# A change to a kernel

A Trainium2 kernel in raw Bass. Each change is traced through the code before it is run; then its result is given, and at the end why.

## The inputs

From the reference program:

~~~python
D_MODEL = 1024
BATCH = 1
SEQ = 512
DEPTH = 1
CHUNK = 64
MAX_STREAM_CHUNKS = 64
POOL_WINDOWS = (2, 4, 8, 16)
POOL_GROUPS = len(POOL_WINDOWS)
D_POOL = D_MODEL // 2
POOL_GW = D_POOL // POOL_GROUPS
D_CONV = D_MODEL // 2
CONV_WIDTH = 31
N_HEADS = 8
QK_NOPE = 64
QK_ROPE = 32
V_HEAD = 64
Q_LORA = 384
KV_LORA = 256
ROPE_THETA = 10000.0
Q_BLOCK = 128
N_BRANCH = 3
OFF_CONV = D_POOL
OFF_Q = OFF_CONV + 2 * D_CONV
OFF_KV = OFF_Q + Q_LORA
OFF_KR = OFF_KV + KV_LORA
OFF_GATE = OFF_KR + QK_ROPE
D_IN = OFF_GATE + N_BRANCH * D_MODEL
IN_SPLITS = (OFF_CONV, OFF_Q, OFF_KV, OFF_KR, OFF_GATE)
N_EXPERTS = 16
N_GROUPS = 4
EXPERTS_PER_GROUP = N_EXPERTS // N_GROUPS
TOPK_GROUPS = 1
TOP_K = 2
D_EXPERT = 512
MOE_BLOCK = 128
D_PLE = 256
DEEPNORM_ALPHA = (2 * DEPTH) ** 0.25
DEEPNORM_BETA = (8 * DEPTH) ** -0.25
LN_EPS = 1e-5
RMS_EPS = 1e-6
DEPTH_2 = 2
N_EVEN = (DEPTH_2 + 1) // 2
N_ODD = DEPTH_2 // 2
ALPHA = (2 * DEPTH_2) ** 0.25
BETA = (8 * DEPTH_2) ** -0.25
def setup_inputs(seed=0):
    out = dict(first_inputs(seed))
    for name, value in second_inputs(seed + 1).items():
        if name != "x":
            out[name + "_2"] = value
    return out
def setup_inputs(seed=0):
    import zlib
    import numpy as np
    out = dict(_drawn_inputs(seed))
    spreads = {}
    factors = {'conv_ln_b': 3.173,
     'q_norm_g': 5.097,
     'kv_norm_g': 4.255,
     'ssm_conv_b_2': 8.0,
     'ssm_d_2': 3.714,
     'ssm_norm_g_2': 8.0,
     'ffn_conv_b_2': 8.0}
    for name, (base, spread) in spreads.items():
        noise = np.random.default_rng([zlib.crc32(name.encode()), seed]).standard_normal(out[name].shape)
        drawn = base * np.exp(spread * noise) if base else spread * noise
        out[name] = jnp.asarray(drawn.astype(out[name].dtype))
    for name, factor in factors.items():
        out[name] = (out[name] * factor).astype(out[name].dtype)
    return out
~~~

## The kernel

This version passes the check below. Parts that the changes do not touch are left out, as marked.

~~~python
from contextlib import ExitStack
import numpy as np
import concourse.bass as bass
from concourse import mybir
F32 = mybir.dt.float32
I32 = mybir.dt.int32
ALU = mybir.AluOpType
ACT = mybir.ActivationFunctionType
AX = mybir.AxisListType
P = 128
S = 512
D = 1024
C8 = D // P
NT = S // P
NS = 4
SLAB = 8
# ... lines 17 to 22 left out
NB = (NEEDED + 1) // 2 * 2 + 2
# ... lines 24 to 43 left out
def starts(rows, k):
    out, at = {}, 0
# ... lines 46 to 51 left out
A0, _ = starts(AUX, 1)
# ... lines 53 to 67 left out
ES = 12
# ... lines 69 to 92 left out
def build(nc, w_stream, x, p, positions, par, cst, sel16, x_tok, y_slots, out):
    with ExitStack() as ctx:
        def sb(name, cols, dt=F32):
            return ctx.enter_context(nc.sbuf_tensor(name, [P, cols], dt))
        def sem(name):
            return ctx.enter_context(nc.semaphore(name))
        ring = sb("ring", NS * SLAB * P)
        Xt, Rt, SQt = sb("X", C8 * S), sb("R", C8 * S), sb("SQ", C8 * S)
        X, R, SQ = (t[:, :].rearrange("p (c s) -> p c s", s=S) for t in (Xt, Rt, SQt))
# ... lines 102 to 106 left out
        bank = [ctx.enter_context(nc.psum_tensor(f"bank{i}", [P, S], F32)) for i in range(8)]
# ... lines 108 to 112 left out
        e_mout, e_aout = [sem(f"e_mout{i}") for i in range(4)], [sem(f"e_aout{i}") for i in range(4)]
        m_full, a_full = sem("m_full"), sem("a_full")
# ... lines 115 to 127 left out
        merged = sem("merged")
# ... lines 129 to 134 left out
        xg_loaded, yo_sent = [sem(f"xg_loaded{n}") for n in range(2)], [sem(f"yo_sent{n}") for n in range(2)]
# ... lines 136 to 154 left out
        def ar(at, n, w=S, rows=slice(0, P)):
# ... lines 156 to 161 left out
        PW = ar(_m["PW"], 2, 528)
        CQ, CKV, KT = ar(_m["CQ"], 3), ar(_m["CKV"], 2), ar(_m["KT"], 2)
        KR, COS, SIN = (arena[:, _m[n]:_m[n] + S] for n in ("KR", "COS", "SIN"))
        RT, MSG, MG = ar(_m["RT"], 2), ar(_m["SG"], 2), ar(_m["MG"], 8)
        H0 = TAPS - 1
        XG, XST, YO = ar(_o["XG"], 2, D), ar(_o["XST"], 2 * C8, P), ar(_o["YO"], 2, D)
        SGB, ACTB, ACTT = (arena[:, _o[n]:_o[n] + S] for n in ("SGB", "ACTB", "ACTT"))
        PG, XTK, YG, MT = ar(_o["PG"], 8), ar(_o["XTK"], 4, D), ar(_o["YG"], 2 * NT, D), ar(_o["MT"], 4, D)
# ... lines 170 to 190 left out
        LAST = 3
        def gate_tile(b):
            return 4 * b - 2 if b else 0
        def down_tile(b, last=False):
            return 4 * b + (2 if last else 4)
# ... lines 196 to 201 left out
        def down_slab(b, last=False):
            return 12 * b + (8 if last else 16)
        ERING = arena[:, _o["MT"]:_o["MT"] + ES * SLAB * P]
# ... lines 205 to 212 left out
        DT, DTE, ACS, TK = (arena[:, _s[n]:_s[n] + S] for n in ("DTV", "DTE", "ACS", "TK"))
# ... lines 214 to 256 left out
        def pair_block(slab, q, k):
            at = ((slab + q // 2) % NS) * SLAB * P + (4 * (q % 2) + k) * P
# ... lines 259 to 279 left out
        def norm(name, c, src, dst, g, b, eps, fn=ACT.Identity, sq=SQ):
            NORMS[name] = dict(c=c, src=src, dst=dst, g=g, b=b, eps=eps, fn=fn, ln=b is not None, sq=sq, **total)
            total["centred"] += c if b is not None else 0
# ... lines 283 to 285 left out
        norm("qrms", 3, CQ, CQ, "q_norm_g", None, "rms_eps", sq=R)
        norm("kvrms", 2, CKV, CKV, "kv_norm_g", None, "rms_eps", sq=R[:, 4:8])
        norm("convln", 4, ZB[:, 8:12], ZB[:, 8:12], "conv_ln_g", "conv_ln_b", "ln_eps", ACT.Silu,
             sq=ar(_m["KH"] + 2048, 4))
        norm("grms0", 4, YY[:, 8:12], YY[:, 8:12], "ssm_norm_g", None, "ln_eps", sq=ZS)
        norm("grms1", 4, YY[:, 12:16], YY[:, 12:16], "ssm_norm_g", None, "ln_eps")
        RNORM = {name: dict(index=n, first=T0[stage] + {"sout": 4, "down0": -4, "down1": -4}.get(stage, 0), alpha=alpha)
                 for n, (name, stage, alpha) in enumerate((
                     ("ln1", "wout", ALPHA1), ("lnm0", "sout", ALPHA2), ("lnf0", "down0", ALPHA2),
# ... lines 295 to 300 left out
        def r_tile(name, m, h):
            return RNORM[name]["first"] + (m if m < 4 else m + 4 * h)
# ... lines 303 to 308 left out
        def norm_done(name, k=None):
            return NORMS[name]["scaled"] + (NORMS[name]["c"] if k is None else k + 1)
        def pg_tile(m, h=0):
            return T0["pg"] + m if m < 6 else T0["ple"] + 6 * h + m - 2
# ... lines 313 to 320 left out
        LN = {"ln_in": dict(index=0, src=X), "ln2": dict(index=1, src=R)}
# ... lines 322 to 328 left out
        def m_read(eng, t, i=None, per=0):
            eng.wait_ge(m_out[t % 4], lin(i, per // 4, t // 4 + 1))
        def a_read(eng, t, i=None, per=0):
            eng.wait_ge(a_out[t % 4], lin(i, per // 4, t // 4 + 1))
# ... lines 333 to 335 left out
            eng.wait_ge(e_afull, lin(i, 8, t + 1))
        def em_read(eng, t, i=None):
            eng.wait_ge(e_mout[t % 4], lin(i, 2, t // 4 + 1))
        def ea_read(eng, t, i=None):
# ... lines 340 to 345 stand in the diff
        def _(sp):
            for h in range(2):
                sp.dma_start(X[:, :, HALF[h]], x[:, HALF[h]].rearrange("(c p) s -> p c s", p=P))\
                    .then_inc(x_loaded[h], 16)
# ... lines 350 to 353 left out
            def load(slab, row, i=None, per=0):
                if slab >= NS:
                    sp.wait_ge(slab_used, lin(i, per, slab - NS + 1))
                src = w_stream[row] if isinstance(row, int) else w_stream[bass.ds(row, 1)].rearrange("o p n -> p (o n)")
                sp.dma_start(ring[:, (slab % NS) * SLAB * P:(slab % NS + 1) * SLAB * P], src)\
                    .then_inc(slab_full[slab % NS], 16)
            def run(first, last, back):
                rounds = (last - first) // NS
                with sp.Fori(0, rounds) as i:
                    for slab in range(first, first + NS):
                        load(slab, i * NS + (slab - back), i, NS)
                for slab in range(first + rounds * NS, last):
# ... lines 366 to 371 left out
            def expert(b, i=None, k=0):
                col = BEI[0:1, b:b + 1] if i is None else BEI[0:1, bass.ds(i * 2 + k, 1)]
                return sp.value_load(col, min_val=0, max_val=EXPERTS - 1)
            def loads(e, slab0, n, row0, i=None):
                for j in range(n):
# ... lines 377 to 380 left out
                    sp.dma_start(ERING[:, (slab % ES) * SLAB * P:(slab % ES + 1) * SLAB * P],
                                 w_stream[bass.ds(row, 1)].rearrange("o p n -> p (o n)"))\
                        .then_inc(e_full[slab % ES], 16)
            rounds = rounds_to_run(sp)
# ... lines 385 to 391 left out
            with sp.Fori(0, rounds) as i:
# ... lines 393 to 395 left out
            loads(expert(LAST, rounds, LAST), down_slab(LAST, True), 4, 8, rounds)
# ... lines 397 to 403 left out
        def _(pe):
            st = dict(n=0, b=0, pending=False)
            def weights(width=1, i=None, per=0):
# ... lines 407 to 410 left out
                at = ((st["n"] % NS) * SLAB + st["b"]) * P
                st["b"] += width
                if st["b"] == SLAB:
                    st["b"], st["n"] = 0, st["n"] + 1
                return ring[:, at:at + width * P]
            def signal(ins, final=None):
                if final is not None:
                    ins.then_inc(final, 1)
# ... lines 419 to 425 stand in the diff
                    w = weights(1, i, per_s)
                    if norm:
# ... lines 428 to 437 stand in the diff
                    body(i)
                assert st["n"] == n0 + slabs and st["b"] == 0
                st["n"] = n0 + slabs * rounds
            def stats(name, waits=(), between=None):
# ... lines 442 to 445 left out
                if n["ln"]:
# ... lines 447 to 453 left out
                    if between:
                        between()
# ... lines 456 to 462 left out
            def provisional_mean(name):
# ... lines 464 to 467 left out
                else:
                    m_read(pe, r_tile(name, 0, 0))
                pe.matmul(abank(t)[:, :], mean_p, R[:, 0], start=True, stop=True).then_inc(a_full, 1)
            def half_mean(name, h):
                t = A0[f"{name}_{h}"]
                if t >= 4:
                    a_read(pe, t - 4)
                pe.wait_ge(half_summed, 2 * LN[name]["index"] + h + 1)
                for n in range(2):
                    mm = pe.matmul(abank(t)[:, 0:H], mean_d, half_sums(h)[:, n], start=(n == 0),
                                   stop=(n == 1 and name == "ln_in"))
                if name == "ln2":
                    a_read(pe, t - 1)
                    for n in range(2):
                        mm = pe.matmul(abank(t)[:, 0:H], mean_d, R[:, 6 + n, HALF[h]], start=False, stop=(n == 1))
                mm.then_inc(a_full, 1)
            def half_mean_square(name, h):
                t = A0[f"{name}_{h}"] + 1
                if t >= 4:
                    a_read(pe, t - 4)
                pe.wait_ge(half_squared, 8 * LN[name]["index"] + 4 * h + 4)
                for n in range(2):
                    pe.matmul(abank(t)[:, 0:H], mean_d, SQ[:, 6 + n, HALF[h]], start=(n == 0), stop=False)
                pe.wait_ge(half_squares, 2 * LN[name]["index"] + h + 1)
                for n in range(2):
                    mm = pe.matmul(abank(t)[:, 0:H], mean_d, SQ[:, n, HALF[h]], start=False, stop=(n == 1))
                mm.then_inc(a_full, 1)
            def r_stats(name, h):
                t = A0[name] + 1 + 2 * h
                a_read(pe, t - 4)
                pe.wait_ge(r_sums, 2 * RNORM[name]["index"] + h + 1)
                pe.matmul(abank(t)[:, 0:H], mean_d, SUM[:, HALF[h]], start=True, stop=False)
                m_read(pe, r_tile(name, 7, h))
                pe.matmul(abank(t)[:, 0:H], mean_d, R[:, 7, HALF[h]], start=False, stop=True).then_inc(a_full, 1)
                a_read(pe, t - 3)
                pe.matmul(abank(t + 1)[:, 0:H], mean_d, SUMSQ[:, HALF[h]], start=True, stop=False)
                pe.wait_ge(r_squared, r_square(name, 7, h))
                pe.matmul(abank(t + 1)[:, 0:H], mean_d, square_of(7)[:, HALF[h]], start=False, stop=True)\
                    .then_inc(a_full, 1)
            def last_tiles(name, rhs, free=None):
                for h in range(2):
# ... lines 509 to 524 stand in the diff
            def four_by_halves(t0, name, between):
                n0 = st["n"]
                for h in range(2):
                    for j in range(4):
                        t, slab = t0 + j, n0 + j
                        if h == 0:
                            if t >= 4:
                                m_read(pe, t - 4)
                            pe.wait_ge(slab_full[slab % NS], 16 * (slab // NS + 1))
                        for k in range(C8):
                            if j == 0:
                                pe.wait_ge(*done(name, h, k))
                            at = ((slab % NS) * SLAB + k) * P
                            mm = pe.matmul(mbank(t)[:, HALF[h]], ring[:, at:at + P], X[:, k, HALF[h]],
# ... lines 539 to 543 left out
                        if (h, j) in between:
                            between[h, j]()
                st["n"] += 4
            def attention(name, first, second, third=None, fourth=None):
                a = ATT[name]
                K = a["K"]
                def scores(h, i=None):
                    pe.wait_ge(att_q, lin(i, 2, a["h0"] + h + 1))
                    for n in range(NT):
                        q, t = NT - 1 - n, T0[name] + 4 * h + n
                        m_read(pe, t - 4, i, 8)
                        k = a["KH"][0:K, h, 0:(q + 1) * P] if i is None else \
                            one(a["KH"][0:K, bass.ds(i * 2 + h, 1), 0:(q + 1) * P])
# ... lines 557 to 568 left out
                def values(h, i=None):
# ... lines 570 to 573 left out
                    for n, blocks in enumerate((((0, 0, 0), (1, 1, 512)),
                                                ((0, 2, 256), (1, 2, 640), (2, 2, 896), (3, 3, 1152)))):
                        t = values_tile(name, h, n)
                        for k, q, at in blocks:
                            cols = (2 * n + 2 - q) * P
                            for e in range(2):
                                mm = pe.matmul(abank(t)[64 * e:64 * e + 64, H - cols:H], a["VB"][:, 4 * e + k, :],
                                               a["PTS"][e][:, at:at + cols], start=(k == 0), stop=(k == 2 * n + 1))
# ... lines 582 to 606 left out
            def products_of(stage, norm, between=None):
# ... lines 608 to 626 left out
                def eight_products():
                    for h in range(2):
                        for n in range(4):
# ... lines 630 to 635 left out
                            for k in range(C8):
                                if n == 0:
                                    pe.wait_ge(*done(norm, h, k))
# ... lines 639 to 647 left out
                def begin(p, i, first=False):
# ... lines 649 to 658 left out
                def product(p, out, w, v, start, used=0, normed=False, between=None):
                    for n, k in enumerate(chunk_pairs(p)):
                        if normed:
                            pe.wait_ge(*done(norm, 0, 2 * k))
# ... lines 663 to 697 left out
            def seven_products(stage, norm, between):
                eight_products, begin, pair = products_of(stage, norm, between)
                eight_products()
                if stage in ("s_in", "fqk"):
                    if stage == "s_in":
                        sixteen_rows("dt", "w_dt")
                    else:
                        sixteen_rows("f", "w_f")
                    for p in range(2, PAIRS[stage]):
                        pair(p, None, p == 2)
                else:
                    pair(2, None, True)
                    pair(3, None)
                    with pe.Fori(2, FT // 2) as i:
                        pair(0, i)
                        pair(1, i)
                st["n"] += 2 * PAIRS[stage]
            Xr = [X[:, k] for k in range(C8)]
            pe.wait_ge(constants_loaded, 16)
            half_mean("ln_in", 0)
            half_mean_square("ln_in", 0)
            half_mean("ln_in", 1)
            four_by_halves(T0["in"], "ln_in", {(0, 1): lambda: half_mean_square("ln_in", 1)})
            tile(T0["in"] + 4, Xr)
# ... lines 722 to 729 left out
            for n in range(8):
                if n < 4:
                    st_tile_free(pe, "in", n)
                tile(T0["uq"] + n, [CQ[:, k] for k in range(3)], norm="qrms" if n == 0 else None)
            for n in range(4):
                tile(T0["uk"] + n, [CKV[:, k] for k in range(2)], norm="kvrms" if n == 0 else None)
# ... lines 736 to 752 left out
            eight_gates, begin_gates, pair_of_gates = products_of("gates", "ln_in")
# ... lines 754 to 765 left out
            for p in range(12):
                pair_of_gates(p, None, p == 0, p == 0)
                st["n"] += 2
                if p == 7:
                    stats("convln", [(merged, 1)], lambda: projections(7))
# ... lines 771 to 777 stand in the diff
                    a_read(pe, t - 4)
                for k in range(C8):
                    if q in (0, 2):
                        pe.wait_ge(*done("ln1", q // 2, k))
# ... lines 782 to 785 left out
            def x_by_token():
                for q in range(NT):
                    for half in range(2):
                        t = A0["xtok1"] + 2 * q + half
# ... lines 790 to 794 left out
            def stats_and_route():
                r_stats("ln1", 1)
# ... lines 797 to 802 left out
            def count():
                t = A0["count"]
# ... lines 805 to 814 left out
            def slot_table():
                t = A0["slots"]
                a_read(pe, t - 4)
                pe.wait_ge(slots_split, 9)
                for g in range(2 * NT):
                    mm = pe.matmul(abank(t)[:, 0:NB], LANE[:, g], INBLK[:, g], start=(g == 0), stop=(g == 2 * NT - 1))
# ... lines 821 to 828 stand in the diff
                for k, w_ in enumerate(lhs):
                    slab = slab0 + k // 2
# ... lines 831 to 837 stand in the diff
            def x_transposes(b, i=None):
                pe.wait_ge(xg_loaded[b % 2], lin(i, 16, 16 * (b // 2 + 1)))
                for n in range(3):
                    t = xt_tile(b) + n
                    if t >= 4:
                        ea_read(pe, t - 4, i)
                    for j in range(3 * n, min(3 * n + 3, C8)):
                        tr = pe.transpose(abank(t)[:, (j - 3 * n) * P:(j - 3 * n + 1) * P],
                                          XG[:, b % 2, j * P:(j + 1) * P], ident)
                    tr.then_inc(e_afull, 1)
            def act_transposes(b, i=None):
                t = actt_tile(b)
                em_read(pe, gate_tile(b) + 1, i)
                ea_read(pe, t - 4, i)
                for j in range(4):
                    tr = pe.transpose(abank(t)[:, j * P:(j + 1) * P], ACTB[:, j * P:(j + 1) * P], ident)
# ... lines 854 to 859 left out
            def down(b, i=None, last=False):
                ea_read(pe, actt_tile(b), i)
                for half in range(2):
                    wide(down_tile(b, last) + half, [ACTT[:, k * P:(k + 1) * P] for k in range(4)],
                         down_slab(b, last) + 2 * half, i)
            def block_of_slots(b, i=None):
                up(b, 0, i)
                act_transposes(b - 1, i)
# ... lines 868 to 881 stand in the diff
            block_of_slots(2)
            block_of_slots(3)
            rounds = rounds_to_run(pe)
            with pe.Fori(0, rounds) as i:
                block_of_slots(4, i)
# ... lines 887 to 896 stand in the diff
                p_chunks = [PLE[:, k] for k in range(2)]
                for j in range(6):
                    t = T0["ple"] + 4 + 6 * h + j
                    slab, block = (n0 + j, 0) if j < 2 else (n0 + 2, 2 * (j - 2))
                    m_read(pe, t - 4)
                    if h == 0 and block == 0:
                        pe.wait_ge(slab_full[slab % NS], 16 * (slab // NS + 1))
                    chunks = Xr if j < 2 else p_chunks
                    for k, v in enumerate(chunks):
                        at = ((slab % NS) * SLAB + block + k) * P
                        mm = pe.matmul(mbank(t)[:, 0:H], ring[:, at:at + P], v[:, HALF[h]],
# ... lines 908 to 917 stand in the diff
                for j in range(4):
                    t = A0[f"mout{h}"] + j
                    a_read(pe, t - 4)
                    for n in range(4):
# ... lines 922 to 926 left out
            ple_half(1, lambda: half_mean("ln2", 0))
            st["n"] += 3
            token_transposes(1)
            def sixteen_rows(name, w):
                t = A0[name]
                a_read(pe, t - 4)
                for k in range(C8):
# ... lines 934 to 941 stand in the diff
                    n, k = at // C8, at % C8
                    t = T0["sout"] + n
                    if k == 0 and n < 4:
                        st_tile_free(pe, "s_in", n)
                    elif k == 0:
                        m_read(pe, t - 4)
                    mm = pe.matmul(mbank(t)[:, :], weights(1), YY[:, k], start=(k == 0), stop=(n < 4 and k == C8 - 1))
                    signal(mm, m_full if n < 4 and k == C8 - 1 else None)
                first_done[0] += count
# ... lines 951 to 1096 left out
        def _(act):
# ... lines 1098 to 1171 left out
            def attention(name, early):
# ... lines 1173 to 1183 left out
                def transposed(h, n, i=None):
                    t, at, w = transposed_tile(name, h, n), (0, 512, 896)[n], (512, 384, 384)[n]
                    a_ready(act, t, i, 8)
                    act.activation(a["PTS"][h % 2][:, at:at + w], abank(t)[:, 0:w], ACT.Copy).then_inc(a_out[t % 4], 1)
                def output(h, n, i=None):
# ... lines 1189 to 1191 left out
                    act.activation(o, abank(t)[:, 0:H], ACT.Copy).then_inc(a_out[t % 4], 1)
# ... lines 1193 to 1230 left out
            def copies(stage, p, i=None):
                a, e, b, c = (st_bank(stage, n)[:, 0:H] for n in range(4))
                act.wait_ge(st_prod, st_at("prod", stage, p, 1, i))
                act.activation(b, a, ACT.Copy).then_inc(st_copy, 1)
                act.wait_ge(st_prod, st_at("prod", stage, p, 2, i))
                act.activation(PROD[stage], e, ACT.Copy).then_inc(st_copy, 1)
# ... lines 1237 to 1239 left out
                act.activation(c, b, ACT.Copy).then_inc(st_copy, 1)
# ... lines 1241 to 1261 left out
            act.activation(UP[:, 3, 16:16 + S], mbank(t)[:, :], ACT.Copy).then_inc(m_out[t % 4], 1)
# ... lines 1263 to 1286 left out
            def split_heads(dst, t, j, scale):
                m_ready(act, t)
                act.activation(dst[0:64, 2 * j], mbank(t)[0:64, :], ACT.Copy, scale=scale).then_inc(act_step, 1)
                act.activation(dst[0:64, 2 * j + 1], mbank(t)[64:128, :], ACT.Copy, scale=scale)\
# ... lines 1291 to 1295 left out
            def latent_values():
                for k in range(4):
                    t = A0["uv"] + k
                    a_ready(act, t)
                    act.activation(ATT["att"]["V"][:, k], abank(t)[:, :], ACT.Copy).then_inc(a_out[t % 4], 1)
# ... lines 1301 to 1307 left out
                act.dma_start(y_slots[LEAST:NB].rearrange("b p (c s) -> p b c s", s=S),
# ... lines 1309 to 1311 left out
            def gate_outputs(p):
# ... lines 1313 to 1316 left out
                outputs("gates", p, GS[:, g], GS[:, g + 1], fn=ACT.Sigmoid, bias1=bias[0], bias2=bias[1])
                act.wait_ge(st_sum, st_at("sum", "gates", p, 2))
                act.activation(GS[:, g + 1, H:S], GS[:, g + 1, H:S], ACT.Sigmoid, bias=bias[1]).then_inc(gate_done, 1)
            for p in range(12):
                if p == 8:
                    squares("convln")
                    normalise("convln", lambda: copies("gates", 8))
                else:
                    copies("gates", p)
                gate_outputs(p)
            residual_norm("ln1")
# ... lines 1328 to 1330 left out
            for q in range(NT):
                for half in range(2):
                    t = A0["xtok1"] + 2 * q + half
                    a_ready(act, t)
                    act.activation(XTK[:, q, half * S:(half + 1) * S], abank(t)[:, :], ACT.Copy)\
                        .then_inc(a_out[t % 4], 1)
            for n in range(4, 8):
                a_read(act, A0["xtok1"] + n)
            act.dma_start(x_tok.rearrange("(q p) d -> p q d", p=P), XTK).then_inc(xtok_sent, 16)
            def ple_gate(m, h=0):
                t, cs = pg_tile(m, h), HALF[h] if m >= 6 else slice(0, S)
                m_ready(act, t)
                act.activation(PG[:, m, cs], mbank(t)[:, 0:cs.stop - cs.start], ACT.Sigmoid).then_inc(m_out[t % 4], 1)
            for m in range(6):
                ple_gate(m)
            def silu(b, i=None):
                t = gate_tile(b)
# ... lines 1348 to 1367 stand in the diff
            silu(2)
            finish(1)
            silu(3)
            finish(2)
            rounds = rounds_to_run(act)
            with act.Fori(0, rounds) as i:
                silu(4, i)
                finish(3, i)
# ... lines 1376 to 1381 stand in the diff
            half_square("ln2", 0)
            ple_gate(7, 1)
            half_deviation("ln2", 0)
            half_scale_and_shift("ln2", 0)
            half_square("ln2", 1)
            half_deviation("ln2", 1)
            half_scale_and_shift("ln2", 1)
            def log1p_in(b, src_tile, bias):
# ... lines 1390 to 1392 left out
                act.activation(b[0:16, 5], abank(t)[64:80, :], ACT.Copy).then_inc(a_out[t % 4], 1)
# ... lines 1394 to 1399 left out
            def to_ends():
                act.wait_ge(dte, 1)
                for c in range(NT):
                    last = ACS[0:16, (c + 1) * P - 1:(c + 1) * P]
                    ins = act.activation(DTE[0:16, c * P:(c + 1) * P], ACS[0:16, c * P:(c + 1) * P], ACT.Exp,
                                         bias=last, scale=-1.0)
                ins.then_inc(a_neg, 1)
            def xbc_silu(t):
                act.wait_ge(xbc_conv, 4 + t + 1)
                act.activation(XBC[:, t], XA[:, t % 4], ACT.Silu, bias=pc("ssm_conv_b", t)).then_inc(xbc_done, 1)
            def z_silu(m):
                act.wait_ge(st_sum, st_at("sum", "s_in", 18 + m, 2))
                act.activation(ZS[:, 2 * m + 1, H:S], ZS[:, 2 * m + 1, H:S], ACT.Silu)
            act.activation(stat[0:16, 50:51], pc("a_log", 0, slice(0, 16)), ACT.Exp).then_inc(a_neg, 1)
            for n in range(4):
                act.wait_ge(st_prod, ST["s_in"]["prod"] + n + 1)
                act.activation((IN1, IN2)[n % 2][:, n // 2], st_bank("s_in", n)[:, :], ACT.Copy).then_inc(st_out, 1)
            for q in range(2, 12):
                copies("s_in", q)
# ... lines 1419 to 1426 left out
                free = (sc_in, q - 1) if q >= 2 else None
                outputs("s_in", q, IN1[:, q % 2], IN2[:, q % 2], free1=free, free2=free)
            for q in range(6):
                copies("s_in", 12 + q)
# ... lines 1431 to 1434 left out
                free = (xbc_conv, 4 + 2 * max(q - 1, 0))
                outputs("s_in", 12 + q, XP[:, n, 3:3 + S], XP[:, n + 1, 3:3 + S], free1=free, free2=free)
            for m in range(4):
                copies("s_in", 18 + m)
# ... lines 1439 to 1447 left out
            act.activation(TK[:, 0:192], abank(t)[:, 0:192], ACT.Copy).then_inc(a_out[t % 4], 1)
            for g in range(2):
                t = A0["btok"] + g
                a_ready(act, t)
                act.activation(BT[:, g], abank(t)[:, :], ACT.Copy).then_inc(a_out[t % 4], 1)
            for g in range(2):
                t = A0["cb"] + g
                a_ready(act, t)
                act.activation(CBS[:, g], abank(t)[:, :], ACT.Copy).then_inc(a_out[t % 4], 1)
            for n in range(6):
                t = A0["state"] + n
                a_ready(act, t)
                act.activation(SQ[:, n], abank(t)[:, :], ACT.Copy).then_inc(a_out[t % 4], 1)
# ... lines 1461 to 1477 left out
            def ffn(layer, after):
                stage = f"up{layer}"
                def silu(p, i):
                    k = 2 * ((p + 1) % 2) + 1
                    act.wait_ge(ffn_conv, lin(i, 4, 48 * layer + 4 + 2 * p))
                    act.activation(TF[:, k], TF[:, k], ACT.Silu).then_inc(ffn_silu, 1)
# ... lines 1484 to 1490 left out
                for n in range(4):
                    act.wait_ge(st_prod, ST[stage]["prod"] + n + 1)
                    act.activation(FP[:, n, 2:2 + S], st_bank(stage, n)[:, :], ACT.Copy).then_inc(st_out, 1)
# ... lines 1494 to 1502 left out
                act.activation(TF[:, 3], TF[:, 3], ACT.Silu).then_inc(ffn_silu, 1)
# ... lines 1504 to 1538 left out
            for q in range(NT):
                t = T0["fv"] + q
                m_ready(act, t)
                act.activation(ATT["fatt"]["V"][:, q, 0:S], mbank(t)[:, :], ACT.Copy).then_inc(m_out[t % 4], 1)
            def more_values():
                for q in range(NT):
                    t = A0["fv"] + q
                    a_ready(act, t)
                    act.activation(ATT["fatt"]["V"][:, q, S:2 * S], abank(t)[:, :], ACT.Copy).then_inc(a_out[t % 4], 1)
# ... lines 1548 to 1551 left out
        def _(dve):
            step = Count(dve_step)
            def sync():
                dve.wait_ge(dve_step, step.now())
            def norm_dve(name, between=None):
                n = NORMS[name]
                t = A0[name]
                if n["ln"]:
# ... lines 1560 to 1566 left out
                    dve.engine_nop().then_inc(a_out[t % 4], 1)
# ... lines 1568 to 1622 left out
            def sums_of_weights(stage, p, i=None):
                first, each = STAGE_SLABS[stage]
                slab = first + each * p
                def blocks(q, n=1):
                    at = ((slab + q // 2) % NS) * SLAB * P + (q % 2) * S
# ... lines 1628 to 1664 left out
            def sums_of_inputs(stage, norm):
                t0 = ST[stage]["inputs"]
                lo, hi = XE[:, :, :, 0:H], XE[:, :, :, H:S]
                dve.wait_ge(*done(norm, 1, 6))
                dve.tensor_tensor(TS[:, 0], lo[:, :, 0], hi[:, :, 0], ALU.subtract).then_inc(st_inputs, 1)
                dve.wait_ge(*done(norm, 1, 7))
# ... lines 1671 to 1676 left out
            def residual_norm(name, last_gate=None):
# ... lines 1678 to 1713 left out
                def variance(h):
# ... lines 1715 to 1719 left out
                    dve.engine_nop().then_inc(a_out[t % 4], 1)
# ... lines 1721 to 1737 left out
                def centre_tile(m, ready):
                    dve.tensor_tensor(R[:, m], R[:, m], abank(t0)[:, :], ALU.subtract).then_inc(ready, 1)
# ... lines 1740 to 1837 left out
            def half_centre(name, h):
# ... lines 1839 to 1844 left out
                dve.engine_nop().then_inc(a_out[t % 4], 1)
# ... lines 1846 to 1922 left out
            for k in range(2):
# ... lines 1924 to 1927 left out
                dve.engine_nop().then_inc(m_out[t % 4], 1)
# ... lines 1929 to 1958 left out
            def pool_mix(g):
# ... lines 1960 to 1967 left out
                for r in range(g + 1):
                    w = 1 << r
                    lo += w
                    dst = PW[:, r % 2]
# ... lines 1972 to 1988 left out
            for r in range(2):
# ... lines 1990 to 1996 left out
                m_read(dve, t)
                m_read(dve, t + 1)
# ... lines 1999 to 2005 left out
            def merge(n):
# ... lines 2007 to 2009 left out
                dve.wait_ge(st_out, st_at("out", "gates", p, 2 + n % 2))
# ... lines 2011 to 2015 left out
                if n < C8:
                    dve.tensor_tensor(MG[:, m], abank(t)[:, :], g, ALU.mult).then_inc(a_out[t % 4], 1)
                else:
                    dve.tensor_tensor(RT[:, m % 2], abank(t)[:, :], g, ALU.mult).then_inc(a_out[t % 4], 1)
                    a_read(dve, t)
                    step.inc(dve.tensor_tensor(MG[:, m], MG[:, m], RT[:, m % 2], ALU.add))
            sums_of_weights("gates", 0)
            for p in range(12):
# ... lines 2024 to 2028 left out
                third_sum("gates", p)
                fourth_output("gates", p, GS[:, 2 * (p % 2) + 1, H:S])
                if p < 7:
                    conv_taps(72 + 8 * p, 76 + 8 * p)
                if p == 6:
                    sync()
                    dve.engine_nop().then_inc(merged, 1)
                if p < 11:
                    sums_of_weights("gates", p + 1)
# ... lines 2038 to 2043 stand in the diff
            dve.wait_ge(y_filled, 16)
            residual_norm("ln1")
            a_read(dve, A0["route"])
            rb = part[:, PAR0["router_bias"]:PAR0["router_bias"] + 16]
# ... lines 2048 to 2087 left out
            t = A0["count"]
# ... lines 2089 to 2154 left out
            t = A0["slots"]
# ... lines 2156 to 2158 left out
            dve.engine_nop().then_inc(a_out[t % 4], 1)
            def x_evacuate(b, i=None):
                for n in range(3):
# ... lines 2162 to 2164 left out
                    at = C8 * (b % 2) + 3 * n
                    dve.tensor_copy(XST[:, at:at + w], abank(t)[:, 0:w * P].rearrange("p (k s) -> p k s", s=P))\
                        .then_inc(e_aout[t % 4], 1)
            def product(b, i=None):
                t = gate_tile(b) + 1
                em_read(dve, t - 1, i)
# ... lines 2171 to 2183 stand in the diff
                half_out(b - 1, i)
            x_evacuate(0)
            x_evacuate(1)
            product(0)
# ... lines 2188 to 2190 left out
            rounds = rounds_to_run(dve)
            with dve.Fori(0, rounds) as i:
                block_of_slots(4, i)
                block_of_slots(5, i)
            half_out(LAST, rounds, True)
            def ple(m, h=0):
                cs = slice(0, S) if m < 4 else HALF[h]
                t = pp_tile(m, h)
                m_read(dve, pg_tile(m, h))
# ... lines 2200 to 2202 left out
                m_read(dve, t)
                step.inc(dve.scalar_tensor_tensor(out=R[:, m, cs], in0=X[:, m, cs], scalar=ALPHA1, in1=PG[:, m, cs],
                                                  op0=ALU.mult, op1=ALU.add))
            def token_outputs(q):
                for n in range(2):
                    dve.wait_ge(yg_loaded[2 * q + n], 16)
                    y, w = YG[:, 2 * q + n], DWT[:, 4 * n + q:4 * n + q + 1]
                    if n == 0:
                        step.inc(dve.tensor_scalar(MT[:, q], y, w, None, ALU.mult))
                    else:
                        sync()
                        dve.scalar_tensor_tensor(out=MT[:, q], in0=y, scalar=w, in1=MT[:, q],
                                                 op0=ALU.mult, op1=ALU.add).then_inc(tok_sum, 1)
# ... lines 2216 to 2227 left out
                a_read(dve, t + 2)
                sync()
                dve.tensor_tensor(half_sums(h), half_sums(h), pairs(R, 2, h), ALU.add).then_inc(half_summed, 1)
                a_read(dve, t + 3)
# ... lines 2232 to 2240 stand in the diff
            token_outputs(2)
            half_centre("ln2", 0)
            half_add_squares("ln2", 0)
            token_outputs(3)
            half_inverse("ln2", 0)
# ... lines 2246 to 2248 left out
            half_centre("ln2", 1)
            half_add_squares("ln2", 1)
            half_inverse("ln2", 1)
# ... lines 2252 to 2291 left out
            sums_of_inputs("s_in", "ln2")
# ... lines 2293 to 2307 left out
                tiles_ready("s_in", m)
# ... lines 2309 to 2330 left out
                tiles_ready("s_in", 8 + m)
# ... lines 2332 to 2336 left out
                tiles_ready("s_in", 12 + q)
# ... lines 2338 to 2379 left out
            for j in range(C8):
                for h in (2 * j, 2 * j + 1):
# ... lines 2382 to 2391 left out
                    dve.engine_nop().then_inc(a_out[t % 4], 1)
# ... lines 2393 to 2520 left out
        def _(pool):
            def attention(name, values_there):
# ... lines 2523 to 2529 left out
                def columns(h, i=None):
                    if h >= 2 or i is not None:
                        a_ready(pool, values_tile(name, h - 2, 1), i, 8)
                    at = h * 64 if i is None else None
# ... lines 2534 to 2564 left out
            def gather(b, i=None):
# ... lines 2566 to 2569 left out
                if i is not None:
                    index = XIDX[:, b % 2:b % 2 + 1]
                    pool.tensor_copy(index, IDX[:, bass.ds(i * 2 + b, 1)]).then_inc(x_index, 1)
# ... lines 2573 to 2579 left out
            rounds = rounds_to_run(pool)
# ... lines 2581 to 2585 left out
            for n in range(2):
                pool.wait_ge(yo_sent[n], lin(rounds, 16, 32))
# ... lines 2588 to 2631 left out
def _stream(a):
# ... lines 2633 to 2651 left out
    for g, name in ((0, "pool_proj"), (2, "mla_proj"), (1, "conv_proj")):
        at = off[6] + g * D
# ... lines 2654 to 2662 left out
    for at in (0, 4 * D, 3 * D):
# ... lines 2664 to 2757 left out
def kernel(**inputs):
# ... lines 2759 to 2774 left out
    y_slots = nc.dram_tensor("y_slots", (NB, P, D), F32, kind="Internal").ap()
# ... lines 2776 to 2779 left out
~~~

## The check

Each version is built for the chip and then run in the instruction-level simulator with its race detector on. The run must end, and the outputs must be finite and agree with the reference within bounds. A version can fail by a data race, a semaphore race, a deadlock, NaN or inf, wrong values, a read of memory that it has not written, or a refusal by the build. The simulator fills memory that was never written with NaN and refuses most reads of bytes that still belong to an earlier tile.

## Change 1, to the kernel above

~~~diff
--- before.py
+++ after.py
@@ -340,6 +340,8 @@
             eng.wait_ge(e_aout[t % 4], lin(i, 2, t // 4 + 1))
         def mbank(t):
             return bank[t % 4]
+        def ebank(t):
+            return bank[(t + 1) % 4]
         def abank(t):
             return bank[4 + t % 4]
         @block.sync
@@ -419,7 +421,7 @@
                 elif st["pending"]:
                     ins.then_inc(slab_used, 1)
                     st["pending"] = False
-            def tile(t, rhs, i=None, per_t=0, per_s=0, norm=None, ready=None, width=S, within=None):
+            def tile(t, rhs, i=None, per_t=0, per_s=0, norm=None, ready=None, width=S, within=None, late=None):
                 if t >= 4:
                     m_read(pe, t - 4, i, per_t)
                 for k, r in enumerate(rhs):
@@ -428,10 +430,12 @@
                         pe.wait_ge(ln_done, norm_done(norm, k))
                     if ready:
                         pe.wait_ge(ready[0], ready[1] + k + 1)
+                    if late and k == len(rhs) - 1:
+                        pe.wait_ge(*late)
                     mm = pe.matmul(mbank(t)[:, 0:width], w, r, start=(k == 0), stop=(k == len(rhs) - 1))
                     signal(mm, m_full if k == len(rhs) - 1 else None)
-                    if within and k == 7:
-                        within()
+                    if within and k == within[0]:
+                        within[1]()
             def loop(rounds, tiles, slabs, body):
                 n0 = st["n"]
                 with pe.Fori(0, rounds) as i:
@@ -509,16 +513,17 @@
                     for m in range(4, C8):
                         if free and h == 0:
                             st_tile_free(pe, free, m - 4)
-                        between = (lambda: r_stats(name, 0)) if h == 1 and m == 4 else None
+                        between = (7, lambda: r_stats(name, 0)) if h == 1 and m == 4 else None
                         tile(r_tile(name, m, h), [r[:, HALF[h]] for r in rhs], width=H, within=between)
-            def out_tiles(name, rhs, free=None, ready=None, begin=None):
+            def out_tiles(name, rhs, free=None, ready=None, begin=None, late=None):
                 for m in range(4):
                     if free:
                         st_tile_free(pe, free, m)
                     if begin and m == 0:
                         begin()
                     else:
-                        tile(r_tile(name, m, 0), rhs, ready=ready if m == 0 else None)
+                        tile(r_tile(name, m, 0), rhs, ready=ready if m == 0 else None,
+                             late=late if m == 0 else None)
                     if m == 1:
                         provisional_mean(name)
                 last_tiles(name, rhs)
@@ -771,7 +776,7 @@
                 else:
                     projections(p)
             pe.wait_ge(merged, 2)
-            out_tiles("ln1", [MG[:, k] for k in range(C8)], "gates")
+            out_tiles("ln1", [MG[:, k] for k in range(C8)], "gates", late=(merged, 3))
             def route(q):
                 t = A0["route"]
                 if q == 0:
@@ -821,8 +826,6 @@
                 mm.then_inc(a_full, 1)
             four_by_halves(T0["pg"], "ln1", {(0, 0): stats_and_route, (0, 3): route_on, (1, 0): count,
                                              (1, 3): slot_table})
-            for m in range(4, 6):
-                tile(pg_tile(m), Xr)
             def wide(t, lhs, slab0, i=None):
                 if t >= 4:
                     em_read(pe, t - 4, i)
@@ -831,7 +834,7 @@
                     if k % 2 == 0:
                         pe.wait_ge(e_full[slab % ES], lin(i, 32, 16 * (slab // ES + 1)))
                     at = (slab % ES) * SLAB * P + (k % 2) * S
-                    mm = pe.matmul(bank[t % 4][:, :], w_, ERING[:, at:at + S], start=(k == 0), stop=(k == len(lhs) - 1))
+                    mm = pe.matmul(ebank(t)[:, :], w_, ERING[:, at:at + S], start=(k == 0), stop=(k == len(lhs) - 1))
                     if k % 2 == 0 and slab > 0:
                         mm.then_inc(e_used, 1)
                 mm.then_inc(e_mfull, 1)
@@ -868,14 +871,18 @@
                 x_transposes(b + 1, i)
                 up(b, 1, i)
                 down(b - 1, i)
-            for m in range(2, 6):
+            def first_transposes():
+                for n in range(6, C8):
+                    a_read(pe, A0["xtok1"] + n)
+                a_read(pe, A0["count"])
+                a_read(pe, A0["slots"])
+                x_transposes(0)
+            tile(pg_tile(4), Xr)
+            tile(pg_tile(5), Xr, within=(5, first_transposes))
+            for m in (2, 3, 4):
                 m_read(pe, pg_tile(m))
-            for n in range(6, C8):
-                a_read(pe, A0["xtok1"] + n)
-            a_read(pe, A0["count"])
-            a_read(pe, A0["slots"])
-            x_transposes(0)
             up(0, 0)
+            m_read(pe, pg_tile(5))
             x_transposes(1)
             up(0, 1)
             block_of_slots(1)
@@ -887,10 +894,9 @@
                 block_of_slots(5, i)
             act_transposes(LAST, rounds)
             down(LAST, rounds, True)
-            for n in range(4):
-                em_read(pe, down_tile(LAST, True) - 2 + n, rounds)
             pe.wait_ge(p_loaded, 16)
             for m in range(4):
+                em_read(pe, down_tile(LAST, True) - 2 + (m + 2) % 4, rounds)
                 tile(pp_tile(m), [PLE[:, k] for k in range(2)])
             def ple_half(h, between=None):
                 n0 = st["n"]
@@ -908,10 +914,10 @@
                                        start=(k == 0), stop=(k == len(chunks) - 1))
                         if k == 0 and (j == 0 if h == 0 else j in (1, 2)):
                             mm.then_inc(slab_used, 1)
-                        if between and j == 0 and k == 3:
+                        if between and j == 0 and k == 6:
                             between()
                     mm.then_inc(m_full, 1)
-                    if h and j == 1:
+                    if h and j == 2:
                         half_mean_square("ln2", 0)
             def token_transposes(h):
                 pe.wait_ge(tok_sum, 2 * h + 2)
@@ -934,8 +940,8 @@
                     r = 64 * (k % 2)
                     mm = pe.matmul(abank(t)[r:r + 16, :], pmat(w, k, 16), X[:, k], start=(k < 2), stop=(k >= C8 - 2))
                 mm.then_inc(a_full, 1)
-            seven_products("s_in", "ln2", {(1, 3): lambda: half_mean("ln2", 1),
-                                            (2, 3): lambda: half_mean_square("ln2", 1)})
+            seven_products("s_in", "ln2", {(2, 0): lambda: half_mean("ln2", 1),
+                                            (3, 0): lambda: half_mean_square("ln2", 1)})
             first_done = [0]
             def sout_first(count):
                 for at in range(first_done[0], first_done[0] + count):
@@ -1348,20 +1354,24 @@
                 if b:
                     em_read(act, gate_tile(b - 1) + 1, i)
                 em_ready(act, t, i)
-                act.activation(SGB, bank[t % 4][:, :], ACT.Silu).then_inc(e_mout[t % 4], 1)
+                act.activation(SGB, ebank(t)[:, :], ACT.Silu).then_inc(e_mout[t % 4], 1)
+            def send(b, i=None, last=False):
+                t = down_tile(b, last)
+                em_read(act, t, i)
+                em_read(act, t + 1, i)
+                dst = y_slots[b] if i is None else y_slots[bass.ds(i * 2 + b, 1)].rearrange("o p d -> p (o d)")
+                act.dma_start(dst, YO[:, b % 2]).then_inc(yo_sent[b % 2], 16)
             def finish(b, i=None, last=False):
                 t = actt_tile(b)
                 ea_ready(act, t, i)
                 act.activation(ACTT, abank(t)[:, :], ACT.Copy).then_inc(e_aout[t % 4], 1)
+                if b:
+                    send(b - 1, i)
                 t = down_tile(b, last)
                 if b >= 2:
                     act.wait_ge(yo_sent[b % 2], lin(i, 16, 16 * (b // 2)))
                 em_ready(act, t, i)
-                act.activation(YO[:, b % 2, 0:S], bank[t % 4][:, :], ACT.Copy).then_inc(e_mout[t % 4], 1)
-                em_read(act, t, i)
-                em_read(act, t + 1, i)
-                dst = y_slots[b] if i is None else y_slots[bass.ds(i * 2 + b, 1)].rearrange("o p d -> p (o d)")
-                act.dma_start(dst, YO[:, b % 2]).then_inc(yo_sent[b % 2], 16)
+                act.activation(YO[:, b % 2, 0:S], ebank(t)[:, :], ACT.Copy).then_inc(e_mout[t % 4], 1)
             silu(0)
             silu(1)
             finish(0)
@@ -1376,6 +1386,7 @@
                 silu(5, i)
                 finish(4, i)
             finish(LAST, rounds, True)
+            send(LAST, rounds, True)
             ple_gate(6)
             ple_gate(7)
             ple_gate(6, 1)
@@ -2038,6 +2049,8 @@
                 if p == 7:
                     norm_dve("convln", lambda: (merge(14), merge(15)))
             merge(22)
+            sync()
+            dve.engine_nop().then_inc(merged, 1)
             merge(23)
             sync()
             dve.engine_nop().then_inc(merged, 1)
@@ -2171,13 +2184,13 @@
                 em_ready(dve, t, i)
                 if b:
                     ea_ready(dve, actt_tile(b - 1), i)
-                dve.tensor_tensor(ACTB, bank[t % 4][:, :], SGB, ALU.mult).then_inc(e_mout[t % 4], 1)
+                dve.tensor_tensor(ACTB, ebank(t)[:, :], SGB, ALU.mult).then_inc(e_mout[t % 4], 1)
             def half_out(b, i=None, last=False):
                 t = down_tile(b, last) + 1
                 if b >= 2:
                     dve.wait_ge(yo_sent[b % 2], lin(i, 16, 16 * (b // 2)))
                 em_ready(dve, t, i)
-                dve.tensor_copy(YO[:, b % 2, S:D], bank[t % 4][:, :]).then_inc(e_mout[t % 4], 1)
+                dve.tensor_copy(YO[:, b % 2, S:D], ebank(t)[:, :]).then_inc(e_mout[t % 4], 1)
             def block_of_slots(b, i=None):
                 x_evacuate(b + 1, i)
                 product(b, i)
@@ -2232,9 +2245,9 @@
             for m in range(4):
                 ple(m)
             token_outputs(0)
+            token_outputs(1)
             ple(4)
             ple(5)
-            token_outputs(1)
             ple(6)
             ple(7)
             ln2_add(0)
~~~

### Trace

1. The hunks in order.
- `ebank(t)` = `bank[(t+1)%4]`, a new map for the expert tiles.
- `tile` gains `late`; `within` becomes a pair (k, function).
- `last_tiles` passes `(7, ...)`; `out_tiles` forwards `late` to m = 0.
- The `ln1` output passes `(merged, 3)`.
- The pg tiles 4 and 5 leave their place before `wide`; `wide` writes `ebank`.
- `first_transposes` runs inside pg tile 5 at k = 5. The waits on pg 2, 3, 4 precede `up(0, 0)`, and pg 5 follows it.
- Four `em_read` waits are spread over the pp tiles.
- `ple_half`: `between` moves from k = 3 to k = 6, the mean square from j = 1 to j = 2.
- `s_in` keys become (2,0) and (3,0).
- ACT: `silu` and `finish` use `ebank`; the YO store becomes `send`, one block later, with one extra at the end.
- DVE: a `merged` increment after `merge(22)`; `product` and `half_out` use `ebank`; `token_outputs(1)` precedes `ple(4)`.

2. `within`. The one printed old user fired at k = 7 and now passes 7. The new user passes 5, and `Xr` has eight chunks, so it fires once. This closes.

3. `late` and `merged`. DVE increments after `merge` at p = 6 (1), after `merge(22)` (2) and after `merge(23)` (3). PE takes `pe.wait_ge(merged, 2)`, multiplies MG chunks 0..6, and waits for 3 before k = 7. Does value 2 cover chunk 6? The final `step.inc(... MG[:, m] ... ALU.add)` is followed by `sync()`, then the nop. The eight MG chunks and merges 0..23 put merge 22 on chunk 6 and merge 23 on chunk 7; the line that sets `m` is left out. The increments come from one engine in order. An `ENGINE_NOP` reaches the engine, and the preceding sync waits on the producers' completion.

4. Tile 0 of wout now begins before `merge(23)`. Could its bank still be read as a gates product bank? `st_tile_free(pe, free, 0)` comes before the tile, and `third_sum` and `fourth_output` for p = 11 precede `merge(22)` on DVE. `merge(23)` reads an `abank`, while wout writes an `mbank`. Apart from the printed `stats("convln", [(merged, 1)], ...)`, which needs only the first increment, other waiters on `merged`, if any, stand in left-out lines.

5. Expert banks at the start. Tile 0 goes to bank 1 and tile 1 to bank 2. PE waits for pg 2, 3, 4, runs `up(0, 0)`, then waits for pg 5. If T0["pg"] is 0 mod 4, pg 5 sits in bank 1 and `up(0, 0)` would write over it. The T0 table is left out, so the residue has to come from elsewhere. With residue 1, pg 4 is in bank 1 and pg 5 in bank 2: exactly tile 0 and then tile 1.

6. The other end gives a second reading. `down_tile(3, True)` is 14, so the waits are for 14, 15, 12, 13 at m = 0..3. Their `ebank`s are 3, 0, 1, 2. These match pp tiles that start at residue 3. There are six pg tiles, and `pg_tile(m)` for m ≥ 6 moves to T0["ple"]; ple following pg directly gives 1 + 6 = 7, residue 3. The two ends agree only on residue 1, so the suspicion has no support in the printed lines, though the table itself is unseen.

7. Are 12..15 the last expert tiles? Gate 3 is 10, 11; down 2 is 12, 13; the last down is 14, 15. Each m_out/e_mout residue sees two more tiles per round, matching `lin(i, 2, t // 4 + 1)`. Each pp tile waits for the reader of its own bank. All users of `bank[t % 4]` in the expert part (`wide`, `silu`, `finish`, `product`, `half_out`) are moved to `ebank`. A consistent rotation keeps t and t-4 on one bank, so `em_read(pe, t - 4, i)` still guards reuse.

8. `first_transposes` inside pg 5. The open accumulation group is in an `mbank`; the transposes write `abank` 0..2, other banks. The Trainium skill's PSUM page says a `first_mm` clears only the bank containing the output, so the group survives. The abanks' last four users, xtok1+6, xtok1+7, count and slots, are waited for first. Could PE block for ever on `xg_loaded`? The gather needs x_tok and the slot indices. ACT copies XTK and sends it before its first `ple_gate`; DVE forms the indices before `x_evacuate(0)`. Nothing printed there needs pg 5 complete. `ple_gate(4)` needs only pg 4, issued earlier.

9. `send`. First trips on ACT: `finish(0)` sends nothing; `finish(1)` sends 0; `finish(2)` waits `yo_sent[0]` ≥ 16, which send 0 supplies, after sending 1. Loop trip i: `finish(3, i)` sends slot 2i + 2 and waits tile 12 + 8i; `finish(4, i)` sends slot 2i + 3 and waits tile 16 + 8i. Trip i + 1 sends slot 2i + 4 and waits tile 20 + 8i, the down tile of block 4 of trip i. After the loop, `finish(LAST, rounds)` sends 2 + 2·rounds and `send(LAST, rounds, True)` sends 3 + 2·rounds on tile 14. With rounds = 0 it is 2 and 3. Every slot is sent once.

10. Counts: each `yo_sent` gets 2 + rounds sends, hence 32 + 16·rounds, which is what Pool waits for. Before the next store on one semaphore, `finish` has waited for the previous one, so no two transfers share it in flight. YO's two halves are guarded for the DMA by both `em_read`s, and for rewriting by the `yo_sent` waits in `finish` and `half_out`.

11. Does the delay make a cycle? `half_out(b)` needs send b-2, which stands in `finish(b-1)`. That needs the ACTT transposes of b-1 and `half_out(b-2)`. PE's `act_transposes(b-1)` needs `product(b-1)`, before `half_out(b-2)` on DVE. `finish(b)` stores its ACTT before `send(b-1)`, so PE can start `down(b)` meanwhile. `half_out(b-1)` needs only earlier work. `send(LAST)` waits for `half_out(LAST)`, which waits for send 1 of the pair, already issued. No cycle. e_mout even residues come from ACT and odd from DVE, so a count passed early by a later tile still implies the earlier one.

12. `ple_half(1)`. `half_mean("ln2", 0)` waits on sums of half 0, whose tiles are all issued. Tile j = 2 waits for t - 4, half 0's j = 4, which DVE reads in `ple(6)` before `ln2_add(0)`. ACT takes `ple_gate(6, 1)` before `half_square("ln2", 0)`; j = 0 finishes right after the mean, before any square is awaited. `ple_gate(7, 1)` comes after the square and is not needed by j = 2. This closes.

13. `s_in` keys. The key test is left out. Old keys (1,3) and (2,3) cannot be (h, n), as h stops at 1, so they read as (n, k); (2,0) and (3,0) exist in ranges 4 and 8. Order is kept, and first-half products need only half 0.

14. `token_outputs(1)` earlier. It waits for `yg_loaded[2]` and `[3]`, which follow the expert stores, not `ple(4)`. Its `sync()` no longer stands after `ple(5)`. Does `ln2_add(0)` lose cover for R chunks 4 and 5? Chunks 6 and 7 never had that sync, and `ln2_add` prints its own `sync()` after `a_read(dve, t + 2)`, before chunks 4 and 5 would be added into the sums. Its opening lines are left out. `tok_sum` keeps its order.

15. Weighing: no certain fault. The riskiest new access is `up(0, 0)` writing bank 1 before pg 5 is known to be read; it rests on the pg residue, which the pp rotation fixes at 1. Smaller risks are an unseen waiter on `merged` and the sync in `ln2_add`. The forecast is that it passes.

Verdict before the run: it passes the check (chance of passing: 84 in 100).

### Result

The version passed the check. It also gave the right result on a Trainium2 chip.

## Why change 1 passed

A near version failed with a data race:

~~~text
PsumBankConflict: PSUM bank conflict (core 0): PE WRITE(bank1) and the earlier Activation READ(bank1) both use PSUM bank 1, partitions 0-31, and nothing orders them: the earlier instruction is Activation instruction #309 and engine PE is only synchronized with Activation instructions through #308.
Prior Instruction I-7524 : ACT Activation wait:S[m_full]>=66 out=[dt.float32@arena_set+9728:[[32800, 128], [1, 512]]] in=[dt.float32@bank1_set:[[512, 128], [1, 512]], 0, 1, 0] func=ActivationFunctionType.Sigmoid  update:S[m_out1]++1
[cut]
~~~

From that version to this one:

~~~diff
--- before.py
+++ after.py
@@ -880,9 +880,8 @@
             tile(pg_tile(4), Xr)
             tile(pg_tile(5), Xr, within=(5, first_transposes))
-            for m in (2, 3):
+            for m in (2, 3, 4):
                 m_read(pe, pg_tile(m))
             up(0, 0)
-            for m in (4, 5):
-                m_read(pe, pg_tile(m))
+            m_read(pe, pg_tile(5))
             x_transposes(1)
             up(0, 1)
~~~

The weakest place was the first expert tile, which PE now issues while the last `pg` gates are still being evacuated. `gate_tile(0)` is 0, so `ebank(0)` is bank 1. The near version let `up(0, 0)` start after only `for m in (2, 3)`. Its message names a PE write of bank 1 against an Activation Sigmoid that reads bank1, waits for `m_full` at 66 and updates `m_out1`. If `m_full` counts one per tile, that is tile 65, residue 1, most likely `pg_tile(4)`; the message does not name the PE instruction, likely the first matmul of `up(0, 0)`.

On that reading T0["pg"] is 61: `pg` 4 in bank 1, `pg` 5 in bank 2. In this version `for m in (2, 3, 4)` makes PE wait for `m_out[1]` to reach 17 before `up(0, 0)`, and `m_read(pe, pg_tile(5))` stands before `up(0, 1)`, which writes `ebank(1)`, bank 2. So each expert tile follows the reader of its own bank.

The deciding rule is that two engines must not touch one PSUM bank and quadrant unordered; it is stated by the PSUM page of the Trainium skill and enforced by the message. Before the change, all of `pg` 2 to 5 were awaited before `up(0, 0)`.

The trace in hindsight. The forecast was right. Steps 5 and 6 decided it: residue 1 puts `pg` 4 in bank 1 and `pg` 5 in bank 2, and the near run's tile 65 supports that residue. Recounted, tile numbers 12 to 15, the pp banks 3, 0, 1, 2, the `yo_sent` total 32 + 16·rounds and the send slots hold. Step 7 names `m_out` beside `e_mout`, but the printed evacuations of the `ebank` tiles increment only `e_mout`, and for them `lin(i, 2, t // 4 + 1)` belongs to `em_read`.

Among the steps resting on left-out lines: 3 (which chunk merge 22 fills), 6 (the `T0` table and `pp_tile`), 8 (`xt_tile`), 13 (the key test in `eight_products`), 14 (the start of `ln2_add`). The pass settles in the simulator the open doubts on `merged` waiters and on `ln2_add`; the chip run gave the right result too.

To carry over. When a change rotates the PSUM bank map of one phase so that it can begin before the previous phase is drained, compute the bank of each first tile and check that the wait before it covers the last reader of that same bank.
